# A change to a kernel

A Trainium2 kernel in Tile. Each change is traced through the code before it is run; then its result is given, and at the end why.

## The inputs

From the reference program:

~~~python
D_MODEL = 1024
BATCH = 1
SEQ = 512
DEPTH = 2
GRID_W = 64
CTX_LEN = 256
N_EVEN = (DEPTH + 1) // 2
N_ODD = DEPTH // 2
HEAD_DIM = 64
ATTN_HEADS = (D_MODEL // 2) // HEAD_DIM
ATTN_KV_HEADS = ATTN_HEADS // 4
ATTN_GROUP = ATTN_HEADS // ATTN_KV_HEADS
WINDOW = 128
ATTN_BLOCK = 128
ROPE_BASE = 10000.0
HGRN_EXPAND = 128
HGRN_WIDTH = D_MODEL // 2
HGRN_HEADS = HGRN_WIDTH // HGRN_EXPAND
HGRN_DK = HGRN_EXPAND
HGRN_DV = HGRN_EXPAND
CHUNK = 64
RET_HEADS = 4
RET_DK = D_MODEL // RET_HEADS
RET_DV = 2 * RET_DK
RET_BASE = 10000.0
FFN_HIDDEN = -(-8 * D_MODEL // (3 * 256)) * 256
A_Q = ATTN_HEADS * HEAD_DIM
A_KV = ATTN_KV_HEADS * HEAD_DIM
EVEN_PARTS = (('a_q', A_Q), ('a_k', A_KV), ('a_v', A_KV), ('b_q', HGRN_WIDTH), ('b_ff', HGRN_WIDTH),
              ('b_fb', HGRN_WIDTH), ('b_i', HGRN_WIDTH), ('b_g', HGRN_WIDTH))
EVEN_IN = A_Q + 2 * A_KV + 5 * HGRN_WIDTH
EVEN_OUT = A_Q + HGRN_HEADS * HGRN_DV
ODD_OUT = RET_HEADS * RET_DV
EPS = 1e-6
def setup_inputs(seed=0):
    out = dict(first_inputs(seed))
    for name, value in second_inputs(seed + 1).items():
        if name != "x":
            out[name + "_2"] = value
    return out
def setup_inputs(seed=0):
    import zlib
    import numpy as np
    out = dict(_drawn_inputs(seed))
    spreads = {}
    factors = {'norm_g': 3.002,
     'attn_qk_norm_g': 8.0,
     'attn_sink': 8.0,
     'hgrn_out_norm_g': 8.0,
     'hgrn_lb': 8.0,
     'conv_dw_b_2': 11.458,
     'conv_ln_b_2': 20.404,
     'diff_lambda_k2_2': 11.322,
     'post_mix_w_2': 4.056,
     'pre_mlp_w_2': 3.759,
     'post_mlp_w_2': 4.194,
     'conv_ln_w_2': 7.074,
     'diff_lambda_k1_2': 3.797,
     'diff_subln_w_2': 5.852,
     'delta_norm_w_2': 8.0}
    for name, (base, spread) in spreads.items():
        noise = np.random.default_rng([zlib.crc32(name.encode()), seed]).standard_normal(out[name].shape)
        drawn = base * np.exp(spread * noise) if base else spread * noise
        out[name] = jnp.asarray(drawn.astype(out[name].dtype))
    for name, factor in factors.items():
        out[name] = (out[name] * factor).astype(out[name].dtype)
    return out
~~~

## The kernel

This version passes the check below. Parts that the changes do not touch are left out, as marked.

~~~python
import math
from contextlib import ExitStack
import numpy as np
import concourse.bass as bass
import concourse.tile as tile
from concourse import mybir
F32 = mybir.dt.float32
F32R = mybir.dt.float32r
U32 = mybir.dt.uint32
I32 = mybir.dt.int32
AF = mybir.ActivationFunctionType
ALU = mybir.AluOpType
AX = mybir.AxisListType
PSUM = bass.MemoryType.PSUM
P = 128
D = 1024
KT = 8
SEQ = 512
CTX = 256
FFN = 2816
def shape_constants():
# ... lines 22 to 25 left out
    same = ch[:, None] == ch[None, :]
# ... lines 27 to 47 left out
    for v, w in enumerate((64, 32, 16)):
        blk = (i // w)[:, None] == (i // w)[None, :]
        if v < 2:
            hs, ht = (s % w) >= w // 2, (t % w) >= w // 2
# ... lines 52 to 57 left out
    tok = np.arange(SEQ)
# ... lines 59 to 86 left out
    dc[:, 0] = i[:, None] % 64 <= n64
    dc[:, 1] = i[:, None] % 64 >= n64
# ... lines 89 to 95 stand in the diff
    c["rrope"] = np.stack([np.cos(ang), np.sin(ang)], 1)
    lg = np.log(1.0 - 2.0 ** (-5.0 - np.arange(4)))
# ... lines 98 to 107 left out
class Kern:
    def __init__(self, tc, I, out, tap=None):
        self.tc, self.nc, self.I, self.out = tc, tc.nc, I, out
        self._tap = tap
        self.load = {"act": 0.0, "dve": 0.0, "pool": 0.0}
        self.np = 0
        self.pd = self.px = None
    def tap(self, name, ap):
        if self._tap is not None and name in self._tap:
# ... lines 117 to 121 left out
    def split(self, hi, lo, src, n, psum=False):
# ... lines 123 to 145 left out
    def sub(self, out, a, b, n, psum=False):
        self.tt(out, a, b, n, ALU.subtract, psum)
    def tt(self, out, a, b, n, op, psum=False):
        nc = self.nc
        e = self.pick(dve=70 + 1.04 * n) if psum else self.pick(dve=70 + 1.04 * n, pool=110 + 2.2 * n)
        (nc.vector if e == "dve" else nc.gpsimd).tensor_tensor(out=out, in0=a, in1=b, op=op)
# ... lines 152 to 169 left out
    def wsplit(self, src):
        _, a, b = src.shape
        hi = self.p_whl.tile([P, 1024], F32R, tag="wh", name="wh")
        lo = self.p_whl.tile([P, 1024], F32R, tag="wl", name="wl")
# ... lines 174 to 187 left out
    def dense_tok(self, w, cols, srcs, evac, kt=KT, banks=None):
        n = sum(c[1] for c in cols)
        kk = min(kt, 1024 // n)
        kr = min(kt, 2048 // n // kk * kk)
        subs = []
        for k0 in range(0, kt, kr):
            raw = self.wload(w, cols, k0 * P, min(kr, kt - k0))
            for a in range(0, raw.shape[1], kk):
                b = min(kk, raw.shape[1] - a)
                subs.append((k0 + a, b, self.wsplit(raw[:, a:a + b])))
        if banks:
            sh, sl, _ = srcs[0]
            pss = [b() for b in banks]
            for k0, b, (wh, wl) in subs:
                for t, ps in enumerate(pss):
                    for j in range(b):
                        k = k0 + j
                        self.mm3(ps[:, :n], sh[:, k, t * P:(t + 1) * P], sl[:, k, t * P:(t + 1) * P],
                                 wh[:, j], wl[:, j], k == 0, k == kt - 1)
            for t, ps in enumerate(pss):
                evac(t, ps[:, :n])
            return
        tt = 0
        for sh, sl, m in srcs:
            for t in range(m // P):
                ps = self.psum()
                for k0, b, (wh, wl) in subs:
                    for j in range(b):
                        k = k0 + j
                        self.mm3(ps[:, :n], sh[:, k, t * P:(t + 1) * P], sl[:, k, t * P:(t + 1) * P],
                                 wh[:, j], wl[:, j], k == 0, k == kt - 1)
                evac(tt, ps[:, :n])
                tt += 1
    def banks(self, es, dense, other=0):
        self.np += 1
        self.pd = es.enter_context(self.tc.tile_pool(name=f"pd{self.np}", bufs=dense, space=PSUM))
        self.px = es.enter_context(self.tc.tile_pool(name=f"px{self.np}", bufs=other, space=PSUM)) if other else None
    def psum(self, shape=None):
# ... lines 226 to 234 left out
        mm(ps, ah, bh, start=first, stop=False)
        mm(ps, ah, bl, start=False, stop=False)
        mm(ps, al, bh, start=False, stop=last)
# ... lines 238 to 253 left out
        ps = self.psx()
# ... lines 255 to 257 left out
        nc, I = self.nc, self.I
# ... lines 259 to 283 left out
        sg = pool.tile([P, 16], F32, tag="csg", name="csg")
# ... lines 285 to 299 left out
        ps = self.psum()
# ... lines 301 to 344 left out
        tt, ts = self.nc.vector.tensor_tensor, self.nc.vector.tensor_scalar
# ... lines 346 to 354 left out
    def rstd_bcast(self, pool, tiles, n, nfeat, eps, bufs=2, gtag=None, ps=None):
        nc = self.nc
        nt = n // P
        accs = []
        for i, xk in enumerate(tiles):
            if gtag:
                sq = pool.tile([P, n], F32, tag=gtag[0], name="sq", bufs=gtag[1])
            else:
                sq = pool.tile([P, n], F32, tag=f"sa{i}" if i < 2 else "sq", name="sq", bufs=1 if i < 2 else bufs)
            nc.scalar.activation(sq, xk, AF.Square)
            if i < 2:
                accs.append(sq)
            else:
                a = accs[i % 2]
                (nc.vector, nc.gpsimd)[i % 2].tensor_tensor(out=a, in0=a, in1=sq, op=ALU.add)
        alloc = ps or self.psx
        pss = alloc()
        bmm = self.bank()
        for t in range(nt):
            for i, a in enumerate(accs):
                bmm(pss[:, t:t + 1], a[:, t * P:(t + 1) * P], self.ones[:, 0:1],
                                 start=(i == 0), stop=(i == len(accs) - 1))
        v = pool.tile([P, nt], F32, tag="nv", name="nv", bufs=2)
        nc.vector.tensor_scalar(out=v, in0=pss[:, :nt], scalar1=1.0 / nfeat, scalar2=eps, op0=ALU.mult, op1=ALU.add)
        y = pool.tile([P, nt], F32, tag="ny", name="ny", bufs=2)
        self.newton_rsqrt(pool, y, v, [P, nt], "nt")
        dg = pool.tile([P, nt, P], F32, tag=gtag[0] if gtag else "ndg", name="ndg", bufs=gtag[1] if gtag else 1)
        ps = alloc()
        for t in range(nt):
            nc.vector.tensor_scalar(out=dg[:, t], in0=self.ident, scalar1=y[:, t:t + 1], scalar2=None, op0=ALU.mult)
            nc.tensor.matmul(ps[:, t * P:(t + 1) * P], self.ones, dg[:, t], start=True, stop=True)
        return ps[:, :n]
    def norm_mod(self, pool, x, n, gs, sh, hh, hl, eps=1e-6):
        nc = self.nc
        rs = self.rstd_bcast(pool, [x[:, k, :n] for k in range(KT)], n, D, eps)
# ... lines 390 to 401 left out
        nc, I = self.nc, self.I
# ... lines 403 to 430 left out
        nc, I = self.nc, self.I
        w = I["even_w_in"][0]
        st = {}
# ... lines 434 to 439 left out
            sg = pool.tile([P, 512], F32, tag="sg", name="sg", bufs=1)
# ... lines 441 to 556 left out
        nc, I = self.nc, self.I
# ... lines 558 to 574 left out
                t = pool.tile([P, 512], F32, tag="qkv", name="qkv", bufs=2)
# ... lines 576 to 582 left out
        qk = pool.tile([P, 6, 10, 64], F32, tag="qk", name="qk")
# ... lines 584 to 590 left out
        for tt in range(6):
# ... lines 592 to 605 left out
        for tt in (4, 5, 0, 1, 2, 3):
# ... lines 607 to 612 left out
                    b = pool.tile([P, 4, 64], F32, tag="rb", name="rb", bufs=2)[:, :nh]
# ... lines 614 to 642 left out
        Pt = pool.tile([P, 4, 640], F32, tag="P", name="P", bufs=1)
# ... lines 644 to 687 left out
        tk = slice(qt * P, qt * P + P)
# ... lines 689 to 697 left out
    def swiglu(self, l, pool, srcs, targets, chunk=4):
        nc, I = self.nc, self.I
# ... lines 700 to 702 left out
        off = [0, srcs[0][2]]
        def first(j0):
# ... lines 705 to 707 left out
            for jj in range(nt):
                sgs = {}
                def ev(j, i, ps, jj=jj, sgs=sgs):
                    n = ps.shape[1]
                    if j == 0:
                        sg = pool.tile([P, 512], F32, tag=f"fs{i}", name="fs", bufs=2)
# ... lines 714 to 717 left out
                    sg = sgs[i]
# ... lines 719 to 724 left out
        def second(j0, H):
            nt = min(chunk, ntile - j0)
            hs = [(H[0][:, :, off[i]:off[i] + s[2]], H[1][:, :, off[i]:off[i] + s[2]], s[2]) for i, s in enumerate(srcs)]
            self.out_proj(wo, P * j0, nt, hs, lambda ct, i, ps: self.add_gated(targets[i][0], targets[i][1], ct, ps, ps.shape[1]))
        H = first(0)
        for j0 in range(0, ntile, chunk):
            nxt = first(j0 + chunk) if j0 + chunk < ntile else None
            second(j0, H)
            H = nxt
# ... lines 734 to 795 left out
    def ret_out(self, h, pool, A, v, g):
# ... lines 797 to 799 left out
        ps = []
# ... lines 801 to 806 left out
        rs = self.rstd_bcast(pool, ps, 512, 512, 1e-6, gtag=("t", 5))
        oh = pool.tile([P, 4, 512], F32R, tag="Ah", name="oh")
        ol = pool.tile([P, 4, 512], F32R, tag="Al", name="ol")
        for d in range(4):
            gd = g[d // 2][:, d % 2]
# ... lines 812 to 816 left out
    def layer1(self):
        tc, nc, I, x, ctx = self.tc, self.nc, self.I, self.x, self.ctx
        with ExitStack() as st:
# ... lines 820 to 823 left out
            with tc.tile_pool(name="n2", bufs=1, side="right") as p_n:
# ... lines 825 to 832 left out
            qk = self.ret_qk(0, p, a, b)
            v = self.ret_v(0, p, a, b)
            gate = self.mpart(1, 0, 2)
            for h in range(4):
# ... lines 837 to 839 left out
                if h < 3:
                    v = self.ret_v(h + 1, p, a, b)
                    qk = self.ret_qk(h + 1, p, a, b)
# ... lines 843 to 845 left out
        with ExitStack() as st:
            self.banks(st, 8)
            p_h = st.enter_context(tc.tile_pool(name="h3", bufs=1, side="right"))
            hh = p_h.tile([P, KT, 512], F32R, tag="hh", name="hh")
            hl = p_h.tile([P, KT, 512], F32R, tag="hl", name="hl")
            p_f = st.enter_context(tc.tile_pool(name="ff1", bufs=1))
# ... lines 852 to 859 left out
    def gates(self, l, pool, hsrc):
        nc, I = self.nc, self.I
# ... lines 862 to 864 left out
        hh, hl, _ = hsrc
# ... lines 866 to 872 stand in the diff
            nc.tensor.transpose(pt[:, 24 * tt:24 * tt + 24], gf[:, tt * P:(tt + 1) * P], self.ident[:24, :24])
        pt3 = pt[:, :96].rearrange("p (a b) -> p a b", a=4)
        T = lambda n: pool.tile([P, 4, 12], F32, tag=n, name=n)
        beta, a, e, u, g = T("beta"), T("ga"), T("ge_"), T("gu"), T("gg")
        nc.scalar.activation(beta, pt3[:, :, 0:12], AF.Sigmoid)
# ... lines 878 to 880 left out
        bc = lambda t: t.unsqueeze(1).to_broadcast([P, 4, 12])
# ... lines 882 to 901 left out
        gc, egc, etl, beg = T("gc"), T("egc"), T("etl"), T("beg")
        for d in range(2):
            sl = slice(6 * d, 6 * d + 6)
# ... lines 905 to 908 left out
        nc.vector.tensor_tensor(out=beg, in0=beta, in1=egc, op=ALU.mult)
        gl = pool.tile([P, 3, 2, 4, 2], F32, tag="gl", name="gl")
# ... lines 911 to 917 stand in the diff
                    o = 16 * f + 8 * d + 2 * tt
                    mm(pg[:, o:o + 2], gb[:, tt], self.dm[:, 4, 0:2], start=True, stop=True)
        nc.scalar.activation(gl.rearrange("p f a b c -> p (f a b c)"), pg[:, :48], AF.Exp)
# ... lines 921 to 931 stand in the diff
                nc.vector.scalar_tensor_tensor(out=c[:, :511], in0=ps[:, 1:], scalar=w(2), in1=c[:, :511], op0=ALU.mult, op1=ALU.add)
                nc.scalar.activation(c, c, AF.Silu)
                self.load["dve"] += 1200
                self.load["act"] += 1000
                pt = self.psf([P, 4, P])
                for tt in range(4):
                    nc.tensor.transpose(pt[:, tt], c[:, tt * P:(tt + 1) * P], self.ident)
                self.evac(tok[z].rearrange("p a b c -> p a (b c)"), pt, 512)
            return g
        for z in range(3):
            self.dense_fm(self.I["w_in_2"][l], [(1664 + 384 * z + P * f, P)], [hsrc], ev(z))
        return tok
    def delta_prep(self, l, f, pool, tok, G):
        nc = self.nc
        mm = nc.tensor.matmul
# ... lines 947 to 953 stand in the diff
        y = pool.tile([P, 2, 4, 2], F32, tag="dy", name="dy")
# ... lines 955 to 957 left out
        b64 = lambda t: t.rearrange("p a b -> p (a b)").unsqueeze(2).to_broadcast([P, 8, 64])
        kq = pool.tile([P, 4, 2, P], F32, tag="kq", name="kq", bufs=2)
        for z, t in ((0, tk), (1, tq)):
# ... lines 961 to 964 left out
            self.evac(kq[:, :, z], pt, 512)
        hs = lambda d: slice(6 * d + 2 * f, 6 * d + 2 * f + 2)
# ... lines 967 to 973 stand in the diff
            pr = self.psx([P, 4, 2, 64])
            mm(pr, self.dm[:, 5], gd, start=True, stop=True)
            nc.vector.tensor_tensor(out=gd, in0=pr, in1=gb("gc", d), op=ALU.subtract)
            e = new("e0") if d == 0 else gd
            nc.vector.tensor_scalar(out=e, in0=gd, scalar1=0.0, scalar2=None, op0=ALU.min)
            nc.scalar.activation(e, e, AF.Exp)
            self.mul(flat(e), flat(e), self.dmc[:, d].unsqueeze(1).to_broadcast([P, 8, 64]), 512)
            E["q", d] = e
            if d == 0:
                E["k", 0] = e
                nc.vector.tensor_scalar(out=gd, in0=gd, scalar1=0.0, scalar2=None, op0=ALU.max)
                nc.scalar.activation(gd, gd, AF.Exp, scale=-1.0)
                self.mul(gd, gd, gb("beta", 0), 512)
                E["l"] = gd
            else:
                eb = new("eb")
                self.tt(eb, gb("beta", 1), eye, 512, ALU.mult)
                pr = self.psx([P, 4, 2, 64])
# ... lines 992 to 1000 stand in the diff
            for tt in range(4):
                for c in range(2):
                    cr = slice(64 * c, 64 * c + 64)
                    mm(pk[cr, :, tt], kq[r, tt, 0, cr], kq[r, tt, :, cr], start=True, stop=True)
            ev = lambda o, z, e: nc.vector.tensor_tensor(out=o[:, h], in0=pk[:, z], in1=e[:, :, h], op=ALU.mult)
            ev(L1, 0, E["l"])
            ev(KK[1], 0, E["k", 1])
            ev(KK[0], 0, E["k", 0])
# ... lines 1009 to 1037 stand in the diff
            nc.vector.tensor_tensor(out=t, in0=g[:, j + 1:, j:j + 1].to_broadcast([64, n, m]),
                                    in1=X[:, j:j + 1, :m].to_broadcast([64, n, m]), op=ALU.mult)
            nc.vector.tensor_tensor(out=X[:, j + 1:, :m], in0=X[:, j + 1:, :m], in1=t, op=ALU.subtract)
        self.load["dve"] += 25000
        nc.scalar.copy(g, X.rearrange("p a b -> p b a"))
# ... lines 1043 to 1064 stand in the diff
                s0 = 64 * c + 32 * d
                c0 = 64 * c + 32 * (1 - d)
                s_, c_ = slice(s0, s0 + 32), slice(c0, c0 + 32)
                sf, cf = slice(32 * d, 32 * d + 32), slice(32 * (1 - d), 32 * (1 - d) + 32)
                pq = self.psx([P, 2, 4, 32])
                for h in range(2):
                    for tt in range(4):
                        mm(pq[c_, h, tt], KK[s_, h, tt, cf], T[s_, 4 * h + tt], start=True, stop=True)
                if d == 0:
                    nc.vector.tensor_tensor(out=Q[c_], in0=pq[c_], in1=G["beta"][c_, :, hs].rearrange("p t h -> p h t").unsqueeze(3)
                                            .to_broadcast([32, 2, 4, 32]), op=ALU.mult)
                else:
                    nc.vector.tensor_copy(Q[c_], pq[c_])
                pz = self.psx([P, 2, 4, 32])
                for h in range(2):
                    for tt in range(4):
                        mm(pz[s_, h, tt], Q[c_, h, tt], Z[c_, 4 * h + tt, cf], start=True, stop=True)
                nc.vector.tensor_scalar(out=Z[s_, :, cf], in0=pz[s_].rearrange("p h t a -> p (h t) a"), scalar1=-1.0,
                                        scalar2=None, op0=ALU.mult)
            U = pool.tile([P, 4, 2, 64], F32, tag=f"U{d}", name="U")
# ... lines 1085 to 1103 left out
    def delta_scan(self, l, f, pool, psa, st, G):
        nc = self.nc
        mm = nc.tensor.matmul
        OI = [pool.tile([P, 4, 2, 2, 64], F32, tag=f"OI{d}", name="OI") for d in range(2)]
        kq = st["kq"]
        f2 = lambda t: t.rearrange("p a b -> p (a b)")
        for n in range(8):
            pas, vns = [None, None], [None, None]
            for d in range(2):
                ch = n if d == 0 else 7 - n
                tt, c = ch // 2, ch % 2
                cr = slice(64 * c, 64 * c + 64)
                U, kd, Aq, wT = st["U"][d], st["kd"][d], st["Aq"][d], st["wT"][d]
                S, Sn = self.S[d][n % 2], self.S[d][(n + 1) % 2]
                pa = psa.tile([P, 512], F32, tag="sA", name="sA")
                if n:
                    mm(pa[cr, 0:128], wT[:, tt, cr], S, start=True, stop=True)
                    mm(pa[cr, 256:384], kq[:, tt, 1, cr], S, start=True, stop=True)
                    vn = pool.tile([P, 2, 64], F32, tag=f"vn{d}", name="vn", bufs=2)
                    nc.vector.tensor_tensor(out=f2(vn[cr]), in0=f2(U[cr, tt]), in1=pa[cr, 0:128], op=ALU.subtract)
                    vn = vn[cr]
                else:
                    vn = U[cr, tt]
                    nc.gpsimd.memset(OI[d][cr, tt, 0], 0.0)
                if n < 7:
                    mm(pa[:, 128:256], f2(kd[cr, tt]), f2(vn), start=True, stop=True)
                for h in range(2):
                    mm(pa[cr, 384 + 64 * h:448 + 64 * h], Aq[cr, h, tt], vn[:, h], start=True, stop=True)
                if n < 7:
                    for h in range(2):
                        hr = slice(64 * h, 64 * h + 64)
                        pk = pa[hr, 128 + 64 * h:192 + 64 * h]
                        if n:
                            nc.vector.scalar_tensor_tensor(out=Sn[hr, hr], in0=S[hr, hr], scalar=G["gl"][hr, f, d, tt, c:c + 1],
                                                           in1=pk, op0=ALU.mult, op1=ALU.add)
                        else:
                            nc.vector.tensor_copy(Sn[hr, hr], pk)
                if n:
                    nc.scalar.copy(OI[d][cr, tt].rearrange("p a b c -> p (a b c)"), pa[cr, 256:512])
                else:
                    nc.scalar.copy(f2(OI[d][cr, tt, 1]), pa[cr, 384:512])
        self.load["dve"] += 8000
        self.load["act"] += 6000
        return OI
    def delta_out(self, l, f, pool, OI, zd, cat, G):
        nc = self.nc
        z = pool.tile([P, 4, 2, 64], F32, tag="o2", name="zt", bufs=3)
        nc.sync.dma_start(z.rearrange("p t a b -> p t (a b)"), zd[:, :, 128 * f:128 * f + 128])
        q = [OI[d][:, :, 0] for d in range(2)]
        for d in range(2):
            b = G["egc"][:, :, 6 * d + 2 * f:6 * d + 2 * f + 2].unsqueeze(3).to_broadcast([P, 4, 2, 64])
            self.tt(q[d], q[d], b, 512, ALU.mult)
            self.tt(q[d], q[d], OI[d][:, :, 1], 512, ALU.add)
        o = pool.tile([P, 4, 2, 64], F32, tag="o2", name="oo", bufs=3)
        self.tt(o, q[0], q[1], 512, ALU.add)
        self.head_norm(pool, o, self.dnw[:, l], 1e-6, 1.0, ("o2", 3))
        self.mul(o, o, z, 512)
        self.to_feature(pool, o, cat, ("o2", 3), self.psx)
    def head_norm(self, pool, o, wrow, eps, mult, tag):
        nc = self.nc
        sq = pool.tile([P, 4, 2, 64], F32, tag=tag[0], name="hsq", bufs=tag[1])
# ... lines 1165 to 1167 left out
        nc.scalar.activation(sq, o, AF.Square)
        nc.vector.tensor_reduce(out=ss, in_=f(sq), axis=AX.X, op=ALU.add)
# ... lines 1170 to 1173 left out
        self.mul(f(o), f(o), y.unsqueeze(2).to_broadcast([P, 8, 64]), 512)
        self.mul(f(o), f(o), wrow.unsqueeze(1).to_broadcast([P, 8, 64]), 512)
    def to_feature(self, pool, o, dst, tag, ps):
        pt = ps([P, 4, P])
        for tt in range(4):
# ... lines 1179 to 1182 left out
    def conv_proj(self, l, pool, hsrc, hd):
        nc = self.nc
# ... lines 1185 to 1191 stand in the diff
                nc.vector.tensor_tensor(out=keep[0], in0=ps, in1=keep[0], op=ALU.mult)
                nc.sync.dma_start(hd[:, keep["z"]], keep[0])
# ... lines 1194 to 1196 left out
    def conv_taps(self, l, pool, hd):
        nc = self.nc
        hp = pool.tile([P, 2, 544], F32, tag="hp", name="hp")
        nc.gpsimd.memset(hp[:, :, 0:15], 0.0)
        nc.gpsimd.memset(hp[:, :, 527:544], 0.0)
        nc.sync.dma_start(hp[:, :, 15:527], hd)
        acc = pool.tile([P, 2, 512], F32, tag="cacc", name="cacc")
        for z in range(2):
            w = lambda t: self.dw[:, l, t, z:z + 1]
            a = acc[:, z]
            bias = self.vec("conv_dw_b_2", 2 * l + z, 1)
            nc.scalar.activation(a, hp[:, z, 0:512], AF.Identity, bias=bias, scale=w(0))
            for t in range(1, 31):
                v = hp[:, z, t:t + 512]
# ... lines 1211 to 1217 stand in the diff
        self.load["dve"] += 31 * 600
        self.load["pool"] += 31 * 1200
        return acc
    def conv_norm(self, l, pool, acc, cat):
        nc = self.nc
        pm = self.psum()
        bmm = self.bank()
        for t in range(4):
            for z in range(2):
# ... lines 1227 to 1240 stand in the diff
            nc.scalar.activation(a, a, AF.Silu, bias=self.vec("conv_ln_b_2", 2 * l + z, 1))
            nc.sync.dma_start(cat[:, z], a)
    def diff_proj(self, l, pool, hsrc, qk):
        nc = self.nc
# ... lines 1245 to 1252 stand in the diff
                    self.load["act"] += 480
                    self.load["dve"] += 662
                    for g in range(4):
                        x = lo if (g % 2, g // 2)[z] else hi
                        nc.sync.dma_start(qk[f][z, g], x)
                self.dense_fm(self.I["w_in_2"][l], [(c0 + P * f, P)], [hsrc], ev)
# ... lines 1259 to 1270 stand in the diff
                for z in range(2):
                    r = 64 * h + 32 * m
                    nc.sync.dma_start(t[:, 512 * z:512 * z + 512].bitcast(F32), qk[f][z, :, r:r + 32])
                s["qk"].append(t)
            if h == 0:
                s["dv"] = pool.tile([P, 4, 2, 64], F32, tag="dv", name="dv", bufs=2)
                nc.sync.dma_start(s["dv"].rearrange("p t a b -> p t (a b)"), vd[:, :, 128 * f:128 * f + 128])
                s["o"] = pool.tile([P, 4, 2, 64], F32, tag="do", name="do", bufs=2)
            else:
                s["dv"], s["o"] = heads[hd - 1]["dv"], heads[hd - 1]["o"]
            s["sm"] = pool.tile([P, 4, 2], F32, tag="dsm", name="dsm", bufs=2)
            s["rs"] = pool.tile([P, 4, 2], F32, tag="drs", name="drs", bufs=2)
            s["mx"] = pool.tile([P, 4, 2], F32, tag="dmx", name="dmx", bufs=2)
        def scores(b):
            hd, qb = b // 4, b % 4
            if qb == 0:
                head(hd)
            s = heads[hd]
            if b % 2 == 0:
                blocks[b // 2] = (self.p_raw.tile([P, 2048], F32, tag="raw", name="dP").rearrange("p (q m c) -> p q m c", q=2, m=2),
                                  self.p_whl.tile([P, 1024], F32R, tag="wl", name="dat").bitcast(F32).rearrange("p (q k c) -> p q k c", q=2, k=4))
            pe = blocks[b // 2][0][:, b % 2]
# ... lines 1293 to 1298 left out
                nc.vector.tensor_tensor_reduce(out=pe[:, m], in0=ps, in1=s["bias"][:, o0:o0 + 512], scale=1.0, scalar=3.0e38,
                                               op0=ALU.add, op1=ALU.min, accum_out=mx)
# ... lines 1301 to 1303 left out
        def outputs(b):
            hd, qb = b // 4, b % 4
# ... lines 1306 to 1308 left out
            sm, rs = s["sm"][:, qb], s["rs"][:, qb]
# ... lines 1310 to 1318 left out
            if qb == 0:
                s["po"], s["bank"] = self.psum([P, 4, 64]), self.bank()
            for kb in range(4):
                s["bank"](s["po"][:, qb], at[:, kb], s["dv"][:, kb, h], start=kb == 0, stop=kb == 3)
            if qb == 3:
                o = s["o"]
                nc.vector.tensor_tensor(out=o[:, :, h], in0=s["po"], in1=s["rs"][:, :, 0:1].to_broadcast([P, 4, 64]), op=ALU.mult)
                if h == 1:
                    f = hd // 2
                    self.head_norm(pool, o, self.dsw[:, l], 1e-5, 1.0 - (0.8 - 0.6 * math.exp(-0.3 * l)), ("do", 2))
                    self.to_feature(pool, o, cat[:, 2 + f], ("do", 2), self.psum)
# ... lines 1330 to 1336 left out
    def second_consts(self, pool, tmp):
        nc, I = self.nc, self.I
        r = lambda ap: ap.rearrange("l a (r p) -> (l a r) p", p=P)
        T = lambda n, s: pool.tile(s, F32, tag=n, name=n)
        self.dm = T("dm", [P, 6, P])
# ... lines 1342 to 1349 stand in the diff
            t = T(n, [P, rows])
            nc.vector.tensor_copy(t, v)
            setattr(self, n, t.rearrange("p (l t c) -> p l t c", l=2, t=3 if n == "cw" else 31))
        self.dnw = T("dnw", [P, 2, 64])
# ... lines 1354 to 1361 stand in the diff
        pr = tmp.tile([P, 2, 2, 32], F32, tag="lamp", name="lamp")
# ... lines 1363 to 1365 left out
        nc.vector.tensor_reduce(out=sm, in_=pr, axis=AX.X, op=ALU.add)
        nc.scalar.activation(sm, sm, AF.Exp)
        self.nlam = T("nlam", [P, 2])
# ... lines 1369 to 1374 left out
    def post_add(self, pool, y, w):
        nc, x = self.nc, self.x
        rs = self.rstd_bcast(pool, [y[:, k] for k in range(KT)], SEQ, D, 1e-6)
        for k in range(KT):
            nc.vector.scalar_tensor_tensor(out=y[:, k], in0=y[:, k], scalar=w[:, k:k + 1], in1=rs, op0=ALU.mult, op1=ALU.mult)
            self.tt(x[:, k], x[:, k], y[:, k], 512, ALU.add)
    def second(self, l):
        tc, nc, I = self.tc, self.nc, self.I
        pd = self.p_dram
        w = I["w_in_2"][l]
        xs = pd.tile([P, KT, 512], F32, tag=f"xs{l}", name="xs")
        zd = pd.tile([P, 4, 384], F32, tag=f"zd{l}", name="zd")
        vd = pd.tile([P, 4, 384], F32, tag=f"vd{l}", name="vd")
        hd = pd.tile([P, 2, 512], F32, tag=f"hd{l}", name="hd")
        qk = [pd.tile([2, 4, P, 512], F32, tag=f"qk{l}{f}", name="qk") for f in range(3)]
        cat = pd.tile([P, KT, 512], F32, tag=f"cat{l}", name="cat")
# ... lines 1391 to 1393 left out
        cv = p_cv.enter_context(tc.tile_pool(name=f"cv{l}", bufs=1, side="right"))
        p_hs = ExitStack()
        p_h = p_hs.enter_context(tc.tile_pool(name=f"h4{l}", bufs=1, side="right"))
        hh = p_h.tile([P, KT, 512], F32R, tag="hh", name="hh")
        hl = p_h.tile([P, KT, 512], F32R, tag="hl", name="hl")
        with tc.tile_pool(name=f"n4{l}", bufs=1, side="right") as p_n:
            self.norm_plain(p_n, self.x, self.vec("pre_mix_w_2", KT * l, KT), hh, hl)
        nc.sync.dma_start(xs, self.x)
        self.p_x.close()
        if l == 0:
            p_2 = self.es.enter_context(tc.tile_pool(name="c2", bufs=1))
            with tc.tile_pool(name="c2t", bufs=1) as tmp:
                self.second_consts(p_2, tmp)
        psa = p_ps.enter_context(tc.tile_pool(name=f"sA{l}", bufs=2, space=PSUM))
        self.pf = p_ps.enter_context(tc.tile_pool(name=f"fx{l}", bufs=2, space=PSUM))
        hs = (hh, hl, 512)
# ... lines 1410 to 1412 left out
        for s in self.S:
            for t in s:
# ... lines 1415 to 1421 stand in the diff
                    nc.scalar.activation(t, ps, act)
                nc.sync.dma_start(dst[:, tt], t)
# ... lines 1424 to 1452 stand in the diff
        p_ps.close()
        with ExitStack() as st:
            E = st.enter_context
# ... lines 1456 to 1458 left out
            self.banks(st, 8)
            y = E(tc.tile_pool(name=f"y{l}", bufs=1, side="right")).tile([P, KT, 512], F32, tag="y", name="y")
# ... lines 1461 to 1468 left out
            with tc.tile_pool(name=f"cc{l}", bufs=1) as pc:
                for r0, c0, kt in ((640, 5, 3), (0, 0, 2), (256, 2, 3)):
                    ch = pc.tile([P, 3, 512], F32R, tag="ch", name="ch", bufs=3)
                    cl = pc.tile([P, 3, 512], F32R, tag="cl", name="cl", bufs=3)
                    for k in range(kt):
                        t = pc.tile([P, 512], F32, tag="ct", name="ct", bufs=4)
# ... lines 1475 to 1477 left out
            with tc.tile_pool(name=f"n5{l}", bufs=1, side="right") as p_n:
# ... lines 1479 to 1488 left out
    def mlp(self, l, pool, hs, y, chunk=4):
        nc, I = self.nc, self.I
# ... lines 1491 to 1511 left out
        H = first(0)
        for j0 in range(0, 32, chunk):
            nxt = first(j0 + chunk) if j0 + chunk < 32 else None
            second(j0, H)
            H = nxt
    def run(self, upto=99):
        tc, nc, I = self.tc, self.nc, self.I
        with ExitStack() as es:
            E = es.enter_context
            self.es = es
            self.p_dram = E(tc.tile_pool(name="scratch", bufs=1, space=bass.MemoryType.DRAM))
            self.p_const = E(tc.tile_pool(name="const", bufs=1))
            self.p_raw = E(tc.tile_pool(name="raw", bufs=2))
            self.p_whl = E(tc.tile_pool(name="whl", bufs=4))
# ... lines 1526 to 1534 left out
            with tc.tile_pool(name="outp", bufs=2) as po, ExitStack() as st:
# ... lines 1536 to 1538 left out
    def layer0(self, es, upto):
        tc, nc, I = self.tc, self.nc, self.I
        xd = self.p_dram.tile([P, KT, 768], F32, tag="xd", name="xd")
        ps_a = ExitStack()
        self.banks(ps_a, 3, 3)
        self.po = ps_a.enter_context(tc.tile_pool(name="po", bufs=2, space=PSUM))
# ... lines 1545 to 1553 left out
        with tc.tile_pool(name="st", bufs=1) as p_s:
# ... lines 1555 to 1563 left out
        with tc.tile_pool(name="gla", bufs=1) as p_g:
            self.gla_consts(p_g)
            self.tap("hh", hh.bitcast(F32))
            for h in range(4):
                st = self.gla_proj(h, p_g, hsrc)
# ... lines 1569 to 1588 left out
        with tc.tile_pool(name="att", bufs=1, side="right") as p_a, tc.tile_pool(name="sc", bufs=2, space=PSUM) as p_sc:
            self.attn_consts(p_a)
            qkv = self.attn_load(p_a, qd)
# ... lines 1592 to 1623 left out
def body(tc, I, out, tap=None, upto=99):
# ... lines 1625 to 1632 left out
def kernel(**inputs):
# ... lines 1634 to 1636 left out
    arrays, I = {}, {}
    given = {name: np.ascontiguousarray(inputs[name]) for name in _INS}
    for name, a in [*given.items(), *(("k_" + k, v) for k, v in shape_constants().items())]:
# ... lines 1640 to 1646 stand in the diff
~~~

## The check

Each version is built for the chip and then run in the instruction-level simulator with its race detector on. The run must end, and the outputs must be finite and agree with the reference within bounds. A version can fail by a data race, a semaphore race, a deadlock, NaN or inf, wrong values, a read of memory that it has not written, or a refusal by the build. The simulator fills memory that was never written with NaN and refuses most reads of bytes that still belong to an earlier tile. Tile gives a tile its slot at its first write; tiles of one tag take their slots in the order in which the code first writes them, while other ready work may be reordered; a deadlock over slots is found when the kernel is built. The race detector takes semaphore waits and drains, with what follows from them, as order. Queue order serves between TensorE's matmuls and transposes, except in the row-tile case below; on another engine it does not order a compute instruction's write after an earlier compute instruction's read, whatever the distance. It also counts as data races, when nothing orders them, two engines on one PSUM bank and 32-partition quadrant, reads included; two matmuls from different row tiles of one tiling mode into one bank and quadrant; and two Pool instructions in which different Q7 cores both read or both write the same 16 partitions, the cores being counted from each operand's start partition. A wait on an engine's compute instruction covers its earlier compute instructions. Most reads of SBUF or PSUM bytes last written under another tensor's name are refused, padding included.

## Change 1, to the kernel above

~~~diff
--- before.py
+++ after.py
@@ -89,7 +89,7 @@
     dc[:, 2] = i[:, None] % 64 == n64
     c["dmc"] = dc.reshape(P, 192)
     c["eye32"] = np.tile(np.eye(32).reshape(1, 1024), (64, 1))
-    c["fm"] = np.stack([-(i // 32 % 2), -(i // 64)], 1)
+    c["half"] = np.stack([i % 64 < 32, i % 64 >= 32], 1)
     c["dist"] = -np.abs(np.arange(896)[None, :] - 384 - i[:, None])
     theta = 1.0 / (10000.0 ** np.linspace(0.0, 1.0, 128))
     ang = theta[:, None] * tok[None, :]
@@ -866,7 +866,7 @@
         ps = self.psum()
         for k in range(KT):
             self.mm3(ps[:24], wh[:, k], wl[:, k], hh[:, k], hl[:, k], k == 0, k == KT - 1)
-        gf = pool.tile([P, 512], F32, tag="E", name="gf", bufs=4)[:24]
+        gf = pool.tile([P, 512], F32, tag="E", name="gf", bufs=5)[:24]
         nc.vector.tensor_copy(gf, ps[:24])
         pt = self.psx()
         for tt in range(4):
@@ -911,7 +911,7 @@
         pg = self.psx()
         for f in range(3):
             for d in range(2):
-                gb = pool.tile([P, 4, P], F32, tag="E", name="gb", bufs=4)
+                gb = pool.tile([P, 4, P], F32, tag="E", name="gb", bufs=5)
                 src = g[:, :, 6 * d + 2 * f:6 * d + 2 * f + 2].unsqueeze(3).to_broadcast([P, 4, 2, 64])
                 self.tt(gb.rearrange("p t (h a) -> p t h a", h=2), src, self.ones4, 512, ALU.mult)
                 for tt in range(4):
@@ -921,11 +921,11 @@
         return dict(beta=beta, gc=gc, egc=egc, etl=etl, beg=beg, gl=gl)
     def delta_proj(self, l, f, pool, hsrc):
         nc = self.nc
-        tok = [pool.tile([P, 4, 2, 64], F32, tag="tok" + n, name="tok" + n) for n in "qkv"]
+        tok = [pool.tile([P, 4, 2, 64], F32, tag="tok" + n, name="tok" + n, bufs=1 if n == "q" else 2) for n in "qkv"]
         cw = self.cw[:, l]
         def ev(z):
             def g(j, i, ps):
-                c = pool.tile([P, 512], F32, tag="pc", name="pc", bufs=4)
+                c = pool.tile([P, 512], F32, tag="pc", name="pc", bufs=3)
                 w = lambda tap: cw[:, tap, 3 * z + f:3 * z + f + 1]
                 nc.scalar.activation(c, ps, AF.Copy, scale=w(1))
                 nc.vector.scalar_tensor_tensor(out=c[:, 1:], in0=ps[:, :511], scalar=w(0), in1=c[:, 1:], op0=ALU.mult, op1=ALU.add)
@@ -947,7 +947,7 @@
         tq, tk, tv = tok
         ss = pool.tile([P, 2, 4, 2], F32, tag="dss", name="dss")
         for z in range(2):
-            sq = pool.tile([P, 4, 2, 64], F32, tag="E", name="dsq", bufs=4)
+            sq = pool.tile([P, 4, 2, 64], F32, tag="E", name="dsq", bufs=5)
             nc.scalar.activation(sq, tok[z], AF.Square)
             nc.vector.tensor_reduce(out=ss[:, z], in_=sq, axis=AX.X, op=ALU.add)
         nc.vector.tensor_scalar(out=ss, in0=ss, scalar1=1e-6, scalar2=None, op0=ALU.add)
@@ -967,7 +967,7 @@
         gb = lambda n, d: G[n][:, :, hs(d)].unsqueeze(3).to_broadcast([P, 4, 2, 64])
         eye = self.dmc[:, 2].unsqueeze(1).unsqueeze(1).to_broadcast([P, 4, 2, 64])
         E = {}
-        new = lambda n: pool.tile([P, 4, 2, 64], F32, tag="E", name=n, bufs=4)
+        new = lambda n: pool.tile([P, 4, 2, 64], F32, tag="E", name=n, bufs=5)
         for d in range(2):
             gd = new("gd")
             self.tt(gd, gb("gc", d), eye, 512, ALU.mult)
@@ -992,9 +992,9 @@
                 mm(pr, self.dm[:, 5], eb, start=True, stop=True)
                 nc.vector.tensor_tensor(out=eb, in0=pr, in1=e, op=ALU.mult)
                 E["k", 1] = eb
-        KK = [pool.tile([P, 2, 4, 64], F32, tag=f"KK{d}", name="KK") for d in range(2)]
-        Aq = [pool.tile([P, 2, 4, 64], F32, tag=f"Aq{d}", name="Aq") for d in range(2)]
-        L1 = pool.tile([P, 2, 4, 64], F32, tag="L1", name="L1")
+        KK = [pool.tile([P, 2, 4, 64], F32, tag=f"KK{d}", name="KK", bufs=2) for d in range(2)]
+        Aq = [pool.tile([P, 2, 4, 64], F32, tag=f"Aq{d}", name="Aq", bufs=2) for d in range(2)]
+        L1 = pool.tile([P, 2, 4, 64], F32, tag="E", name="L1", bufs=5)
         for h in range(2):
             r = slice(64 * h, 64 * h + 64)
             pk = self.psx([P, 2, 4, 64])
@@ -1009,29 +1009,26 @@
             ev(Aq[0], 1, E["q", 0])
             ev(Aq[1], 1, E["q", 1])
         self.load["dve"] += 3400 + 1800
-        gd_ = self.p_dram.tile([P, 2, 512], F32, tag=f"gd{l}{f}", name="gdd")
+        gd_ = self.p_dram.tile([64 * 2080 + 2048], F32, tag=f"gd{l}{f}", name="gdd")
         for d, t in ((0, L1), (1, KK[1])):
-            nc.sync.dma_start(gd_[:, d], t.rearrange("p a b c -> p (a b c)"))
-        VB, kd = [], []
+            for c in range(2):
+                nc.sync.dma_start(self.dview(gd_, (4 * d + 2 * c) * 2080, [[64, 64], [8 * 2080, 8], [1, 64]]),
+                                  t[64 * c:64 * c + 64].rearrange("p a b c -> p (a b) c"))
+        kd = []
         for d in range(2):
-            v = pool.tile([P, 4, 2, 2, 64], F32, tag=f"VB{d}", name="VB")
-            self.tt(v[:, :, :, 0], tv, gb("beta", d), 512, ALU.mult)
-            self.tt(v[:, :, :, 1], tk, gb("beg", d), 512, ALU.mult)
-            k = pool.tile([P, 4, 2, 64], F32, tag=f"kd{d}", name="kd")
+            k = pool.tile([P, 4, 2, 64], F32, tag=f"kd{d}", name="kd", bufs=2)
             self.tt(k, tk, gb("etl", d), 512, ALU.mult)
-            VB.append(v)
             kd.append(k)
-        return dict(VB=VB, kd=kd, kq=kq, KK=KK, Aq=Aq, gd=gd_)
+        return dict(kd=kd, kq=kq, KK=KK, Aq=Aq, gd=gd_, tk=tk, tv=tv)
+    def dview(self, t, off, dims):
+        return bass.AP(tensor=t.tensor, offset=t.offset + off, ap=dims)
     def delta_solve(self, l, f, pool, st):
         nc = self.nc
         g = pool.tile([64, 32, 32], F32, tag="chG", name="chG")
         X = pool.tile([64, 32, 32], F32, tag="chX", name="chX")
         tmp = pool.tile([64, 256], F32, tag="chT", name="chT")
-        lanes = lambda d, c, b: slice(32 * d + 16 * c + 8 * b, 32 * d + 16 * c + 8 * b + 8)
-        blocks = [(d, c, b, 64 * c + 32 * b) for d in range(2) for c in range(2) for b in range(2)]
-        for d, c, b, o in blocks:
-            nc.sync.dma_start(g[lanes(d, c, b)], st["gd"][o:o + 32, d].rearrange("i (n j) -> n i j", n=8)[:, :, 32 * b:32 * b + 32])
-        nc.sync.dma_start(X.rearrange("p a b -> p (a b)"), self.I["k_eye32"])
+        nc.sync.dma_start(g, self.dview(st["gd"], 0, [[2080, 64], [64, 32], [1, 32]]))
+        nc.scalar.dma_start(X.rearrange("p a b -> p (a b)"), self.I["k_eye32"])
         for j in range(31):
             n, m = 31 - j, j + 1
             t = tmp[:, :n * m].rearrange("p (a b) -> p a b", a=n)
@@ -1043,22 +1040,30 @@
         xd = self.p_dram.tile([2, 64, 1024], F32, tag=f"xd{l}{f}", name="xd")
         nc.sync.dma_start(xd[0], X.rearrange("p a b -> p (a b)"))
         nc.sync.dma_start(xd[1], g.rearrange("p a b -> p (a b)"))
-        Z = [pool.tile([P, 8, 64], F32, tag=f"Z{d}", name="Z") for d in range(2)]
-        T = [pool.tile([P, 8, 32], F32, tag=f"Tb{d}", name="Tb") for d in range(2)]
-        for d in range(2):
-            nc.gpsimd.memset(Z[d], 0.0)
-        for d, c, b, o in blocks:
-            v = lambda x: xd[x, lanes(d, c, b)].rearrange("n (i j) -> i n j", i=32)
-            nc.sync.dma_start(Z[d][o:o + 32, :, 32 * b:32 * b + 32], v(1 - d))
-            if b == d:
-                nc.sync.dma_start(T[d][o:o + 32], v(d))
-        st["Z"], st["T"] = Z, T
+        st["xd"] = xd
     def delta_uw(self, l, f, pool, st, G):
         nc = self.nc
         mm = nc.tensor.matmul
         st["U"], st["wT"] = [], []
+        xd = st["xd"]
+        Zs = [pool.tile([P, 8, 64], F32, tag=f"Z{d}", name="Z") for d in range(2)]
+        Ts = [pool.tile([P, 8, 32], F32, tag=f"Tb{d}", name="Tb") for d in range(2)]
         for d in range(2):
-            Z, T, KK, VB = st["Z"][d], st["T"][d], st["KK"][d], st["VB"][d]
+            v = lambda x: self.dview(xd, x * 65536 + 4096 * d, [[32, P], [8192, 8], [1, 32]])
+            Zc = pool.tile([P, 8, 32], F32, tag="Q", name="Zc", bufs=2)
+            nc.sync.dma_start(Zc, v(1 - d))
+            nc.sync.dma_start(Ts[d], v(d))
+            self.tt(Zs[d].rearrange("p n (b j) -> p n b j", b=2), Zc.unsqueeze(2).to_broadcast([P, 8, 2, 32]),
+                    self.half.unsqueeze(1).unsqueeze(3).to_broadcast([P, 8, 2, 32]), 512, ALU.mult)
+        VBs = []
+        for d in range(2):
+            v = pool.tile([P, 4, 2, 2, 64], F32, tag=f"VB{d}", name="VB")
+            gb = lambda n: G[n][:, :, 6 * d + 2 * f:6 * d + 2 * f + 2].unsqueeze(3).to_broadcast([P, 4, 2, 64])
+            self.tt(v[:, :, :, 0], st["tv"], gb("beta"), 512, ALU.mult)
+            self.tt(v[:, :, :, 1], st["tk"], gb("beg"), 512, ALU.mult)
+            VBs.append(v)
+        for d in range(2):
+            Z, T, KK, VB = Zs[d], Ts[d], st["KK"][d], VBs[d]
             hs = slice(6 * d + 2 * f, 6 * d + 2 * f + 2)
             Q = pool.tile([P, 2, 4, 32], F32, tag="Q", name="Q", bufs=2)
             for c in range(2):
@@ -1185,7 +1190,7 @@
         keep = {}
         def ev(j, i, ps):
             if j % 2 == 0:
-                sg = pool.tile([P, 512], F32, tag="pc", name="csg", bufs=4)
+                sg = pool.tile([P, 512], F32, tag="pc", name="csg", bufs=3)
                 nc.scalar.activation(sg, ps, AF.Sigmoid)
                 keep[0] = sg
             else:
@@ -1211,7 +1216,7 @@
                 if z == 0:
                     nc.vector.scalar_tensor_tensor(out=a, in0=v, scalar=w(t), in1=a, op0=ALU.mult, op1=ALU.add)
                 else:
-                    m = pool.tile([P, 512], F32, tag="cm", name="cm", bufs=2)
+                    m = pool.tile([P, 512], F32, tag="cm", name="cm", bufs=1)
                     nc.scalar.activation(m, v, AF.Copy, scale=w(t))
                     nc.gpsimd.tensor_tensor(out=a, in0=a, in1=m, op=ALU.add)
         self.load["act"] += 31 * 480
@@ -1227,14 +1232,14 @@
                 bmm(pm[:, t:t + 1], acc[:, z, t * P:(t + 1) * P], self.ones[:, 0:1], start=z == 0, stop=z == 1)
         mu = pool.tile([P, 4], F32, tag="cmu", name="cmu")
         nc.vector.tensor_scalar(out=mu, in0=pm[:, :4], scalar1=1.0 / 256, scalar2=None, op0=ALU.mult)
-        dg = pool.tile([P, 4, P], F32, tag="cm", name="cdg", bufs=2)
+        dg = pool.tile([P, 4, P], F32, tag="cn", name="cdg", bufs=3)
         pb = self.psum()
         for t in range(4):
             nc.vector.tensor_scalar(out=dg[:, t], in0=self.ident, scalar1=mu[:, t:t + 1], scalar2=None, op0=ALU.mult)
             nc.tensor.matmul(pb[:, t * P:(t + 1) * P], self.ones, dg[:, t], start=True, stop=True)
         for z in range(2):
             nc.vector.tensor_tensor(out=acc[:, z], in0=acc[:, z], in1=pb, op=ALU.subtract)
-        rs = self.rstd_bcast(pool, [acc[:, 0], acc[:, 1]], 512, 256, 1e-5, gtag=("cm", 2), ps=self.psum)
+        rs = self.rstd_bcast(pool, [acc[:, 0], acc[:, 1]], 512, 256, 1e-5, gtag=("cn", 3), ps=self.psum)
         for z in range(2):
             a = acc[:, z]
             nc.vector.scalar_tensor_tensor(out=a, in0=a, scalar=self.vec("conv_ln_w_2", 2 * l + z, 1), in1=rs, op0=ALU.mult, op1=ALU.mult)
@@ -1245,8 +1250,8 @@
         for f in range(3):
             for z, scale, c0 in ((0, -float(np.float32(32 ** -0.5)), 512), (1, 1.0, 896)):
                 def ev(j, i, ps, f=f, z=z, scale=scale):
-                    hi = pool.tile([P, 512], F32, tag="pc", name="dhi", bufs=4)
-                    lo = pool.tile([P, 512], F32, tag="pc", name="dlo", bufs=4)
+                    hi = pool.tile([P, 512], F32, tag="pc", name="dhi", bufs=3)
+                    lo = pool.tile([P, 512], F32, tag="pc", name="dlo", bufs=3)
                     nc.scalar.activation(hi.bitcast(F32R), ps, AF.Copy, scale=scale)
                     nc.vector.scalar_tensor_tensor(out=lo.bitcast(F32R), in0=ps, scalar=scale, in1=hi,
                                                    op0=ALU.mult, op1=ALU.subtract)
@@ -1259,12 +1264,14 @@
     def diff(self, l, pool, qk, vd, cat, between):
         nc = self.nc
         heads, blocks = {}, {}
+        dist = pool.tile([P, 896], F32, tag="dist", name="dist")
+        nc.scalar.dma_start(dist, self.I["k_dist"])
         def head(hd):
             f, h = hd // 2, hd % 2
             slope = [2.0 ** -2, 2.0 ** -4, 2.0 ** -6, 2.0 ** -8, 2.0 ** -1, 2.0 ** -3][hd]
             s = heads[hd] = {}
             s["bias"] = pool.tile([P, 896], F32, tag="abias", name="abias", bufs=2)
-            nc.gpsimd.tensor_scalar(out=s["bias"], in0=self.dist, scalar1=-slope, scalar2=0.0, op0=ALU.mult, op1=ALU.add)
+            nc.gpsimd.tensor_scalar(out=s["bias"], in0=dist, scalar1=-slope, scalar2=0.0, op0=ALU.mult, op1=ALU.add)
             s["qk"] = []
             for m in range(2):
                 t = self.p_whl.tile([P, 1024], F32R, tag="wh", name="dqk")
@@ -1342,8 +1349,8 @@
         nc.scalar.dma_start(self.dm, I["k_dm"].rearrange("p (a b) -> p a b", a=6))
         self.dmc = T("dmc", [P, 3, 64])
         nc.scalar.dma_start(self.dmc, I["k_dmc"].rearrange("p (a b) -> p a b", a=3))
-        self.fm = T("fm", [P, 2])
-        nc.scalar.dma_start(self.fm, I["k_fm"])
+        self.half = T("half", [P, 2])
+        nc.scalar.dma_start(self.half, I["k_half"])
         self.ones4 = self.ones.unsqueeze(1).to_broadcast([P, 4, P]).rearrange("p t (h a) -> p t h a", h=2)
         for n, src, rows in (("cw", "delta_conv_w_2", 54), ("dw", "conv_dw_w_2", 124)):
             v = self.vec_rows(tmp, [r(I[src])], n + "r")
@@ -1354,8 +1361,6 @@
         nc.scalar.dma_start(self.dnw, I["delta_norm_w_2"].partition_broadcast(P))
         self.dsw = T("dsw", [P, 2, 64])
         nc.scalar.dma_start(self.dsw, I["diff_subln_w_2"].partition_broadcast(P))
-        self.dist = T("dist", [P, 896])
-        nc.scalar.dma_start(self.dist, I["k_dist"])
         lam = tmp.tile([P, 4, 2, 32], F32, tag="lam", name="lam")
         for i, n in enumerate(("q1", "k1", "q2", "k2")):
             nc.scalar.dma_start(lam[:, i], I[f"diff_lambda_{n}_2"].partition_broadcast(P))
@@ -1415,7 +1420,7 @@
                 nc.gpsimd.memset(t, 0.0)
         def park(dst, act=None):
             def ev(tt, ps):
-                t = pool.tile([P, 384], F32, tag="pc", name="pk", bufs=4)
+                t = pool.tile([P, 384], F32, tag="pc", name="pk", bufs=3)
                 if act is None:
                     self.evac(t, ps, 384)
                 else:
@@ -1424,29 +1429,38 @@
             return ev
         banks = [self.psum, self.psum, self.psf, self.psf]
         G = self.gates(l, pool, hs)
-        sd, tok = {}, {}
+        sd, tok, OI = {}, {}, {}
+        def prep(f):
+            sd[f] = self.delta_prep(l, f, pool, tok[f], G)
+            self.delta_solve(l, f, pool, sd[f])
+        def scan(f):
+            OI[f] = self.delta_scan(l, f, pool, psa, sd[f], G)
+        def out(f):
+            self.delta_out(l, f, rb, OI[f], zd, cat[:, 5 + f], G)
         tok[0] = self.delta_proj(l, 0, pool, hs)
+        prep(0)
+        tok[1] = self.delta_proj(l, 1, pool, hs)
+        prep(1)
         self.conv_proj(l, pool, hs, hd)
-        sd[0] = self.delta_prep(l, 0, pool, tok[0], G)
-        self.delta_solve(l, 0, pool, sd[0])
-        tok[1] = self.delta_proj(l, 1, pool, hs)
+        self.delta_uw(l, 0, pool, sd[0], G)
+        scan(0)
+        tok[2] = self.delta_proj(l, 2, pool, hs)
+        acc = self.conv_taps(l, cv, hd)
+        self.delta_uw(l, 1, pool, sd[1], G)
+        prep(2)
         self.dense_tok(w, [(2816, 384)], [hs], park(zd, AF.Silu), banks=banks)
-        for f in range(3):
-            self.delta_uw(l, f, pool, sd[f], G)
-            OI = self.delta_scan(l, f, pool, psa, sd[f], G)
-            if f < 2:
-                sd[f + 1] = self.delta_prep(l, f + 1, pool, tok[f + 1], G)
-                self.delta_solve(l, f + 1, pool, sd[f + 1])
-            self.delta_out(l, f, pool, OI, zd, cat[:, 5 + f], G)
-            if f == 0:
-                tok[2] = self.delta_proj(l, 2, pool, hs)
-                acc = self.conv_taps(l, cv, hd)
-                self.dense_tok(w, [(1280, 384)], [hs], park(vd), banks=banks)
-                self.diff_proj(l, pool, hs, qk)
-                p_hs.close()
+        self.dense_tok(w, [(1280, 384)], [hs], park(vd), banks=banks)
+        self.diff_proj(l, pool, hs, qk)
+        p_hs.close()
         p_rb = ExitStack()
         rb = p_rb.enter_context(tc.tile_pool(name=f"rb{l}", bufs=1, side="right"))
-        self.diff(l, rb, qk, vd, cat, lambda f: self.conv_norm(l, cv, acc, cat) if f == 0 else None)
+        out(0)
+        scan(1)
+        out(1)
+        self.delta_uw(l, 2, pool, sd[2], G)
+        scan(2)
+        out(2)
+        self.diff(l, rb, qk, vd, cat, lambda f: self.conv_norm(l, rb, acc, cat) if f == 0 else None)
         p_rb.close()
         p_cv.close()
         p_dl.close()
@@ -1640,7 +1654,7 @@
         arrays[f"in_{name}_dram"] = a
         I[name] = nc.dram_tensor(f"in_{name}_dram", a.shape, mybir.dt.from_np(a.dtype), kind="ExternalInput").ap()
     out = nc.dram_tensor("out_0_dram", (1, SEQ, D), F32, kind="ExternalOutput").ap()
-    with tile.TileContext(nc) as tc:
+    with tile.TileContext(nc, schedule_with_timeline_sim=True) as tc:
         body(tc, I, out[0])
     r = run_bass_kernel_spmd(nc, [arrays], core_ids=[0])
     return r.results[0]["out_0_dram"]
~~~

### Trace

1. The hunks in order.
- `c["fm"]` gives way to `c["half"]`, [128,2].
- Tag "E" goes from 4 to 5 slots for gf, gb, dsq and `new`.
- tokk and tokv get 2 slots, tokq keeps 1. "pc" goes from 4 to 3.
- KK, Aq and kd get 2 slots, and L1 moves to "E".
- gd_ becomes a flat DRAM tile of 64*2080+2048 words with skewed writes. VB moves to delta_uw.
- delta_solve reads g in one DMA. The Z/T loads move to delta_uw through `dview`, with Zc on tag "Q".
- "cm" goes from 2 slots to 1. conv_norm uses "cn" with 3 slots, now in rb.
- dist moves from the constants to rb. self.fm becomes self.half.
- `second` is reordered, with delta_out in rb. TileContext gets `schedule_with_timeline_sim=True`.

2. Constants. `half` stacks two boolean columns: p=0 gives (1,0), p=40 gives (0,1), p=64 gives (1,0), p=127 gives (0,1). The old `fm` was an integer array feeding an F32 tile by a sync-class DMA, so the unseen end of shape_constants must convert dtype. The exact conversion is left out. No printed line still reads `self.fm` or `self.dist`. self.half is loaded in second_consts before any delta_uw.

3. Is the gd_ write inside its tile, and do writes overlap? The offset is (4d+2c)*2080, plus 64i + 16640n + j. The source `t[64c:64c+64]` viewed "p (a b) c" is [64,8,64], with n = 4h+tt, matching dims 64,8,64. A block covers 4096 words and the next (d,c) starts 4160 later, so the blocks are disjoint. The last, d=1 c=1 n=7, begins at 62*2080=128960 and ends at 133055, below 135168.

4. Does the g read pick the diagonal blocks? Lane L reads 2080L + 64i + j for i,j < 32. With L = 8n+4d+2c, b=0, that is rows 0..31, columns 0..31. With b=1 the base adds 2080 = 32*64+32, so row 32+i, column 32+j. Lane 0 starts at 0. Lane 27 (n=3, d=0, c=1, b=1) is at 56160 = 26*2080+2080. Lane 63 ends at 131040+2015 = 133055. Every word read was written, and the gaps at 4096..4159 are never touched.

5. The elimination treats each lane alike and starts from the same identity in every lane, so the new lane order is harmless there. xd[0] holds X and xd[1] its transpose, each 65536 words.

6. Read back: x*65536 + 4096d + 32p + 8192n + j. For p = 64c+32b+i, 32p = 2048c+1024b+32i. Lane 8n+4d+2c+b times 1024 gives the same sum. At p=0, n=0, d=0 the offset is 0. At p=96, n=3, d=1: 4096+3072+24576 = 31744 = 31*1024, lane 24+4+2+1 = 31. At p=127, n=7, d=1, j=31 it is 4096+4064+57344+31 = 65535. All in bounds.

7. Is Z what it was? Zc takes v(1-d), as Z did. The product with half keeps columns 32b..32b+31 and makes the rest a finite value times 0. half viewed [P,1,2,1] broadcasts to [P,8,2,32], three free dimensions, SBUF only, legal on VectorE or Pool. T now fills all rows, yet the reader takes `T[s_...]` with s0 = 64c+32d, the b=d rows, which equal the old ones. The memset removed with the old Z left nothing uncovered, since tt writes all 64 columns.

8. DRAM order. A DMA reading what another wrote needs the first one's completion semaphore, as the Trainium skill states in its DMA page. The hand-built view passes `t.tensor`, so accesses still name the tile's tensor and Tile can add that wait. How Tile treats a one-dimensional DRAM tile, or `t.offset` on it, is not printed.

9. Does "E" hold? In delta_prep the live tiles are gd(d=0)=E["l"], e0, gd(d=1)=E["q",1], eb, L1: five for five slots. L1 is first written after those four. The dsq tiles end with their reduce. The next prep takes slots after the evacuations and the L1 DMA, none of which waits on the later prep. No circular wait.

10. Slots across the new order.
- tokq: proj(1) needs prep(0) finished, and prep(0) is earlier.
- tokk/tokv: f=0 and f=1 hold both slots; proj(2) takes the f=0 pair, last read in delta_uw(0), which comes before it.
- kq, kd, KK, Aq: prep(2) takes the f=0 slots, last read in scan(0) (KK in delta_uw(0)), earlier.
- U and wT: uw(1) follows scan(0), and uw(2) follows scan(1).
- OI: scan(1) reuses the slots after out(0), scan(2) after out(1). With a single slot this ordering is needed and present.
- Z, Tb and VB: each uw finishes with them before the next.
- Q: Zc, Zc, Q(d=0), Q(d=1). Q(d=0) waits for the first Zc, consumed by its multiply.

11. Is "pc" at 3 enough? diff_proj keeps hi and lo, conv_proj one sigmoid at a time, delta_proj one c. Never above three live in printed lines.

12. "cn": cdg is finished by its matmuls; then sq0, sq1 and ndg fill three slots. "cm" with one slot only serialises ScalarE's product against Pool's add. In rb, "o2" holds z, oo, hsq; to_feature's tile takes a slot after hsq or z is done.

13. Data flow in `second`. hd is stored in conv_proj before conv_taps. zd is parked before out(0). hs is last used by diff_proj, before `p_hs.close()`. `rb` is bound before out(0) calls the closure. rb opens on the right above cv, where h4 stood. S is not read at n=0, and scans write only diagonal quarters, so the off-diagonal zeros survive all three scans.

14. Space. Left pool: tokk/tokv +4096, KK +4096, Aq +4096, kd +4096, L1 -2048, E +2048, pc -2048, o2 -6144. The constants lose 3584 and cv loses 2048. The net is +2560 bytes per partition while h4 is open. rb holds abias 7168, dist 3584, dv 4096, do 4096, o2 6144, cn 6144 = 31232 plus small columns, near the 32768 that hh and hl gave up. The whole total cannot be formed.

15. Pool neighbours. The new multiplies and VB products start at partition 0 and span 128, so each core stays on its own 16. The existing `memset(OI[d][cr, tt, 0])` starts at partition 64 for d=1. Its core mapping differs from full-span Pool work, and the reorder plus the timeline flag changes its neighbours. In scan(0) VB and Z products may precede it on Pool, and scan(1) follows out(0) products. The memset shares no bytes with most of them. Whether Tile orders such pairs is not visible, so this stays open as a possible race, not a shown one.

16. PSUM tiles and matmul flags are unchanged. The scans use the same psa tag of two slots. Moving work between them adds no new bank sharing.

17. Weighing. No printed line shows a fault. The open places are the space total (H), the Pool memset neighbours (B) and the flat DRAM tile. The riskiest new access is the skewed g read; it is closed by the write dims `[[64, 64], [8 * 2080, 8], [1, 64]]` and the read's own stride of 2080, which lands exactly on row 32, column 32. The forecast is a pass.

Verdict before the run: it passes the check (chance of passing: 75 in 100).

### Result

The version passed the check.

## Why change 1 passed

A near version deadlocked:

~~~text
DeadlockException: Deadlock detected!
Tile drs_20886 (needed by I-20951, InstReciprocal from kernel.py::1317) is waiting for a slot of tag 'drs' (without tag= or offset=, a tile's tag is its name) of pool 'rb0' (bufs=2); all of that tag's slots are held by drs_20581, drs_20782.
Tile sq_20663 (needed by I-20664, InstActivation from kernel.py::364) is waiting for a slot of tag 'cm' of pool 'cv0' (bufs=1); all of that tag's slots are held by sq_20661.
If the tiles on a line above must be live at the same time, raise bufs= for their tag or give some of them another tag.
  line 1657, in kernel: with tile.TileContext(nc, schedule_with_timeline_sim=True) as tc:
~~~

From that version to this one:

~~~diff
--- before.py
+++ after.py
@@ -1233,5 +1233,5 @@
         mu = pool.tile([P, 4], F32, tag="cmu", name="cmu")
         nc.vector.tensor_scalar(out=mu, in0=pm[:, :4], scalar1=1.0 / 256, scalar2=None, op0=ALU.mult)
-        dg = pool.tile([P, 4, P], F32, tag="cm", name="cdg", bufs=1)
+        dg = pool.tile([P, 4, P], F32, tag="cn", name="cdg", bufs=3)
         pb = self.psum()
         for t in range(4):
@@ -1240,5 +1240,5 @@
         for z in range(2):
             nc.vector.tensor_tensor(out=acc[:, z], in0=acc[:, z], in1=pb, op=ALU.subtract)
-        rs = self.rstd_bcast(pool, [acc[:, 0], acc[:, 1]], 512, 256, 1e-5, gtag=("cm", 1), ps=self.psum)
+        rs = self.rstd_bcast(pool, [acc[:, 0], acc[:, 1]], 512, 256, 1e-5, gtag=("cn", 3), ps=self.psum)
         for z in range(2):
             a = acc[:, z]
@@ -1461,5 +1461,5 @@
         scan(2)
         out(2)
-        self.diff(l, rb, qk, vd, cat, lambda f: self.conv_norm(l, cv, acc, cat) if f == 0 else None)
+        self.diff(l, rb, qk, vd, cat, lambda f: self.conv_norm(l, rb, acc, cat) if f == 0 else None)
         p_rb.close()
         p_cv.close()
~~~

The place closest to breaking is `rstd_bcast` as called from `conv_norm`. With `gtag` set, both squares take the same tag. The first is not read until `bmm(pss[:, t:t + 1], a[:, t * P:(t + 1) * P], ...)`, which comes after both squares are written and reads both. Two slots are therefore the least that works.

The near version passed `gtag=("cm", 1)`. Its message matches: `sq_20663`, needed by an activation, waits on tag 'cm' of 'cv0', whose one slot `sq_20661` holds. That first square cannot be released before matmuls that follow the second square. The `drs` wait in 'rb0' is likely downstream, because `conv_norm` runs inside `diff` through the callback; the message does not name that link.

This version uses `gtag=("cn", 3)` and tag "cn" for `cdg`. `cdg`, the first square and the second take three slots, and `ndg` takes the slot `cdg` leaves after its matmuls. Moving the call to `rb` puts those 6144 bytes per partition in that pool, while "cm" keeps one slot for the `conv_taps` product, where one tile at a time suffices. The kernel before the change was protected by `gtag=("cm", 2)`.

The rule comes from the code's order of uses and from the message: tiles of one tag live together need that many slots.

The trace in hindsight. The forecast was right. Step 12 decided it: it counts `cdg`, both squares and `ndg` against three slots and sees that one "cm" slot only serialises the tap products. It does not say that two squares must be live together, which is the point the near version failed on. The result settles, for the build and simulator, the space total of step 14, the flat DRAM tile of step 8 and the Pool memset doubt of step 15. Step 2 rested on a left-out dtype conversion, step 14 on a total that could not be formed, and step 15 on ordering not visible in the print. Behaviour on a chip was not run.

To carry over. When a change cuts the slots of a tag or passes a tag and count into a helper, count the helper's tiles that are live until one common later read, here the two squares read by the same matmul loop. A count that is enough for one user of the tag, such as `conv_taps`, need not be enough for another.
